# A change to a kernel

A Trainium2 kernel in Tile. Each change is traced through the code before it is run; then its result is given, and at the end why.

## The inputs

From the reference program:

~~~python
D_MODEL = 1024
BATCH = 1
SEQ = 1024
DEPTH = 1
PLE_DIM = 256
HEAD_DIM = 64
DIFF_HEADS = 4
DIFF_QK = 2 * HEAD_DIM
DIFF_V = 2 * HEAD_DIM
DIFF_WIDTH = DIFF_HEADS * DIFF_V
DIL_HEADS = 8
DIL_WIDTH = DIL_HEADS * HEAD_DIM
DIL_PATTERNS = ((128, 1), (512, 4), (2048, 16))
MIX_WIDTH = DIFF_WIDTH + DIL_WIDTH
Q_BLOCK = 128
NORM_EPS = 1e-6
MASK_VALUE = -1e30
IN_SPLIT_SIZES = (
    DIFF_HEADS * DIFF_QK,
    DIFF_HEADS * DIFF_QK,
    DIFF_WIDTH,
    DIL_WIDTH,
    DIL_WIDTH,
    DIL_WIDTH,
    MIX_WIDTH,
)
IN_WIDTH = sum(IN_SPLIT_SIZES)
IN_SPLIT_IDX = tuple(int(v) for v in np.cumsum(IN_SPLIT_SIZES)[:-1])
kernel_name = "hymba_diff_dilated_alibi_ple_encoder"
_drawn_inputs = setup_inputs
def setup_inputs(seed: int = 0) -> dict:
    key = jax.random.key(seed)
    ks = jax.random.split(key, 20)
    f32 = jnp.float32
    def gain(k, n):
        return 1.0 + 0.02 * jax.random.normal(k, (DEPTH, n), f32)
    return {
        "x": jax.random.normal(ks[0], (BATCH, SEQ, D_MODEL), f32),
        "p": jax.random.normal(ks[1], (DEPTH, BATCH, SEQ, PLE_DIM), f32),
        "mix_norm_g": gain(ks[2], D_MODEL),
        "w_in": jax.random.normal(ks[3], (DEPTH, D_MODEL, IN_WIDTH), f32) * D_MODEL ** -0.5,
        "diff_q_norm_g": gain(ks[4], HEAD_DIM),
        "diff_k_norm_g": gain(ks[5], HEAD_DIM),
        "lambda_q1": 0.1 * jax.random.normal(ks[6], (DEPTH, HEAD_DIM), f32),
        "lambda_k1": 0.1 * jax.random.normal(ks[7], (DEPTH, HEAD_DIM), f32),
        "lambda_q2": 0.1 * jax.random.normal(ks[8], (DEPTH, HEAD_DIM), f32),
        "lambda_k2": 0.1 * jax.random.normal(ks[9], (DEPTH, HEAD_DIM), f32),
        "diff_sub_norm_g": gain(ks[10], DIFF_V),
        "dil_q_norm_g": gain(ks[11], HEAD_DIM),
        "dil_k_norm_g": gain(ks[12], HEAD_DIM),
        "w_out": jax.random.normal(ks[13], (DEPTH, MIX_WIDTH, D_MODEL), f32) * MIX_WIDTH ** -0.5,
        "ple_norm_g": gain(ks[14], D_MODEL),
        "w_ple_gate": jax.random.normal(ks[15], (DEPTH, D_MODEL, D_MODEL), f32) * D_MODEL ** -0.5,
        "w_ple_proj": jax.random.normal(ks[16], (DEPTH, PLE_DIM, D_MODEL), f32) * PLE_DIM ** -0.5,
    }
def setup_inputs(seed=0):
    import zlib
    import numpy as np
    out = dict(_drawn_inputs(seed))
    spreads = {}
    factors = {'mix_norm_g': 4.633,
     'diff_q_norm_g': 8.0,
     'diff_k_norm_g': 8.0,
     'lambda_q1': 7.445,
     'lambda_k2': 8.0,
     'diff_sub_norm_g': 24.464,
     'dil_q_norm_g': 8.0,
     'dil_k_norm_g': 8.0,
     'ple_norm_g': 200.0,
     'p': 3.675,
     'w_ple_gate': 5.254,
     'w_ple_proj': 3.681}
    for name, (base, spread) in spreads.items():
        noise = np.random.default_rng([zlib.crc32(name.encode()), seed]).standard_normal(out[name].shape)
        drawn = base * np.exp(spread * noise) if base else spread * noise
        out[name] = __import__('jax').numpy.asarray(drawn.astype(out[name].dtype))
    for name, factor in factors.items():
        out[name] = (out[name] * factor).astype(out[name].dtype)
    return out
~~~

## The kernel

This version passes the check below. Parts that the changes do not touch are left out, as marked.

~~~python
from contextlib import ExitStack
import concourse.bass as bass
import concourse.tile as tile
from concourse import mybir
from concourse.masks import make_identity
from concourse._compat import with_exitstack
F32 = mybir.dt.float32
F32R = mybir.dt.float32r
F16 = mybir.dt.float16
I32 = mybir.dt.int32
AF = mybir.ActivationFunctionType
ALU = mybir.AluOpType
AX = mybir.AxisListType
PSUM = bass.MemoryType.PSUM
DRAM = bass.MemoryType.DRAM
P = 128
S = 1024
D = 1024
NT = 8
EPS = 1e-6
LAM_INIT = 0.2
# ... lines 22 to 37 stand in the diff
@with_exitstack
def tile_hybrid_layer(ctx: ExitStack, tc, xT, w_att, w_z, w_o, w_g, w_p, pT, vec, lamv, tdil, tdiff, outT):
    nc = tc.nc
    V, A, G, T = nc.vector, nc.scalar, nc.gpsimd, nc.tensor
    cst = ctx.enter_context(tc.tile_pool(name="cst", bufs=1, reuse_waits="tile"))
    drm = ctx.enter_context(tc.tile_pool(name="drm", bufs=1, space=DRAM))
    small = ctx.enter_context(tc.tile_pool(name="small", bufs=2, reuse_waits="tile"))
# ... lines 45 to 49 left out
    A.dma_start(vec_sb, vec)
    lam_sb = cst.tile([P, 4, 64], F32, name="lam_sb")
    A.dma_start(lam_sb.rearrange("p a b -> p (a b)"), lamv.broadcast_to([P, 256]))
# ... lines 53 to 60 left out
    V.reduce_sum(lsum, lprod, axis=AX.X)
    A.activation(lsum, lsum, AF.Exp)
# ... lines 63 to 67 left out
        V.tensor_scalar(out=y.bitcast(I32), in0=a.bitcast(I32), scalar1=1, scalar2=None, op0=ALU.arith_shift_right)
        V.tensor_scalar(out=y.bitcast(I32), in0=y.bitcast(I32), scalar1=-1.0, scalar2=float(0x5F3759DF), op0=ALU.mult, op1=ALU.add)
        for _ in range(steps):
# ... lines 71 to 73 left out
    qk_d = {n: drm.tile([2, 4, P, S], F32, name=f"{n}_d") for n in ("bq", "bk", "dq", "dk")}
    bv_d = drm.tile([S, 8, 128], F32, name="bv_d")
    dv_d = drm.tile([S, 4, 256], F32, name="dv_d")
    zs_d = drm.tile([4, P, S], F32, name="zs_d")
    rs_d = drm.tile([NT, P], F32, name="rs_d")
    st_d = drm.tile([4, 8, S], F32, name="st_d")
    f_d = drm.tile([2, 8, S], F32, name="f_d")
    sub_d = drm.tile([4, NT, P], F32, name="sub_d")
    def split(hi, lo, src, engine=None):
        A.copy(hi, src)
        (engine or V).tensor_sub(lo, src, hi.bitcast(F32))
    def pool(name, bufs=1, **kw):
# ... lines 86 to 92 stand in the diff
    def qk_scale(n):
        return {"bq": qgain[:, 0:1], "dq": qgain[:, 1:2], "bk": vec_sb[:, C_BK : C_BK + 1], "dk": vec_sb[:, C_DK : C_DK + 1]}[n]
    def qk_factor(n, ss, g):
        fac = small.tile([P, NT, g], F32, tag="fac", name=f"fac_{n}")
        tmp = small.tile([P, NT, g], F32, tag="factmp", name=f"factmp_{n}")
        ssn = small.tile([P, NT, g], F32, tag="facs", name=f"facs_{n}")
        V.tensor_mul(ssn, ss, r2[:, :, None].broadcast_to([P, NT, g]))
        V.tensor_scalar(out=ssn, in0=ssn, scalar1=1.0 / 64, scalar2=EPS, op0=ALU.mult, op1=ALU.add)
        newton(fac, ssn, tmp)
        V.tensor_mul(fac, fac, rstd[:, :, None].broadcast_to([P, NT, g]))
        return fac
    with ExitStack() as pa:
# ... lines 105 to 110 stand in the diff
            wr = wp.tile([P, 512], F32, tag="wraw", bufs=6, name=f"wr_{c}_{d}")
            nc.sync.dma_start(wr, w_att[d * P : (d + 1) * P, c * 512 : (c + 1) * 512])
            wh = wp.tile([P, 512], F32R, tag="whi", bufs=13, name=f"wh_{c}_{d}")
            wl = wp.tile([P, 512], F32R, tag="wlo", bufs=13, name=f"wl_{c}_{d}")
            split(wh, wl, wr)
            return wh, wl
        def mm3(ps, t, d, w):
            ts_ = slice(t * P, (t + 1) * P)
# ... lines 119 to 121 left out
        def finish_bv(t, ps):
            vt = ap_.tile([P, 8, 2, 64], F32R, tag="vt", bufs=4, name=f"vt_{t}")
            psv = ps.rearrange("p (h w) -> p h w", h=8)
            A.activation(vt[:, :, 0, :], psv, AF.Copy, scale=rstd[:, t : t + 1])
            V.scalar_tensor_tensor(out=vt[:, :, 1, :], in0=psv, scalar=rstd[:, t : t + 1], in1=vt[:, :, 0, :].bitcast(F32), op0=ALU.mult, op1=ALU.subtract)
            nc.sync.dma_start(bv_d[t * P : (t + 1) * P].rearrange("t h w -> t (h w)"), vt.rearrange("p h a w -> p (h a w)").bitcast(F32))
        def qk_raw(c, t, ps, ss):
            raw = ap_.tile([P, 512], F32, tag="raw", bufs=9, name=f"raw_{c}_{t}")
            A.copy(raw, ps)
            sq = ap_.tile([P, 512], F32, tag="sq", bufs=2, name=f"sq_{c}_{t}")
            G.tensor_mul(sq, raw, raw)
            V.reduce_sum(ss[:, t, :], sq.rearrange("p (g w) -> p g w", g=8), axis=AX.X)
            return raw
        def qk_finish(c, raws, ss):
# ... lines 136 to 138 left out
            for half in range(2):
                hi = ap_.tile([P, 4, 512], F32R, tag="qkhi", name=f"hi_{n}_{half}")
                lo = ap_.tile([P, 4, 512], F32R, tag="qklo", name=f"lo_{n}_{half}")
                for tt in range(4):
                    t = 4 * half + tt
                    raw = raws[t]
                    rv = raw.rearrange("p (g w) -> p g w", g=8)
                    G.tensor_mul(rv, rv, fac[:, t, :, None].broadcast_to([P, 8, 64]))
                    tp = ps_t.tile([P, 4, P], F32, tag="t", name=f"tp_{n}_{t}")
                    for f in range(4):
                        T.transpose(tp[:, f, :], raw[:, f * P : (f + 1) * P], ident)
                    ts_ = slice(tt * P, (tt + 1) * P)
                    A.activation(hi[:, :, ts_], tp, AF.Copy, scale=gain)
                    V.scalar_tensor_tensor(out=lo[:, :, ts_], in0=tp, scalar=gain, in1=hi[:, :, ts_].bitcast(F32), op0=ALU.mult, op1=ALU.subtract)
                for s_, tl in enumerate((hi, lo)):
                    nc.sync.dma_start(qk_d[n][s_][:, :, half * 512 : half * 512 + 512].rearrange("f p t -> p f t"), tl.bitcast(F32))
        ps0 = [ps_mm.tile([P, 512], F32, tag="mm", name=f"mm_0_{t}") for t in range(6)]
        w0 = []
        for d in range(8):
            xt = ap_.tile([P, S], F32, tag="vt", bufs=4, name=f"xt_{d}")
            A.dma_start(xt, xT[d * P : (d + 1) * P, :])
            w0.append(w_tiles(0, d))
            g = vec_sb[:, C_G1 + d : C_G1 + d + 1]
            A.activation(h_hi[:, d, :], xt, AF.Copy, scale=g)
            V.scalar_tensor_tensor(out=h_lo[:, d, :], in0=xt, scalar=g, in1=h_hi[:, d, :].bitcast(F32), op0=ALU.mult, op1=ALU.subtract)
            if d == 0:
                A.activation(acc, xt, AF.Square)
            else:
                sqx = ap_.tile([P, S], F32, tag="vt", bufs=4, name=f"sqx_{d}")
                A.activation(sqx, xt, AF.Square)
                G.tensor_add(acc, acc, sqx)
            for t in range(6):
                mm3(ps0[t], t, d, w0[d])
        pst = ps_t.tile([P, 4, P], F32, tag="t", name="tp_ms")
# ... lines 173 to 177 left out
        V.tensor_scalar(out=ms, in0=pstf[:, 0:NT], scalar1=1.0 / D, scalar2=EPS, op0=ALU.mult, op1=ALU.add)
        newton(rstd, ms, mst)
        V.tensor_mul(r2, rstd, rstd)
        pst2 = ps_t.tile([P, 4, P], F32, tag="t", name="tp_rs")
# ... lines 182 to 184 left out
        nc.sync.dma_start(rs_d, rrow)
        w_next = w0
        for c in range(3):
# ... lines 188 to 191 left out
            for t in range(NT):
# ... lines 193 to 200 left out
                else:
                    raws.append(qk_raw(c, t, ps, ss))
                if t == 5 and c < 2:
                    w_next = [w_tiles(c + 1, d) for d in range(8)]
            if c < 2:
# ... lines 206 to 215 stand in the diff
            for c in range(6):
                n, part = ("dq", "dk", "dv")[c // 2], c % 2
                col = 1536 + c * 256
                wt = []
                for b in range(4):
                    wr = wp.tile([P, 2, 256], F32, tag="wraw", bufs=3, name=f"w2r_{c}_{b}")
                    nc.sync.dma_start(wr, w_att[b * 256 : (b + 1) * 256, col : col + 256].rearrange("(a p) n -> p a n", p=P))
                    wh = wp.tile([P, 2, 256], F32R, tag="whi", bufs=6, name=f"w2h_{c}_{b}")
                    wl = wp.tile([P, 2, 256], F32R, tag="wlo", bufs=6, name=f"w2l_{c}_{b}")
                    split(wh, wl, wr)
                    wt.append((wh, wl))
# ... lines 227 to 230 left out
                for tp_ in range(4):
                    ps = ps_m.tile([P, 2, 256], F32, tag="m", name=f"mm2_{c}_{tp_}")
                    for a in range(2):
                        ts_ = slice((2 * tp_ + a) * P, (2 * tp_ + a + 1) * P)
# ... lines 235 to 239 left out
                    if n == "dv":
                        vt = ap_.tile([P, 2, 2, 2, P], F32R, tag="vt", bufs=2, name=f"vt2_{c}_{tp_}")
                        for a in range(2):
                            t = 2 * tp_ + a
                            psv = ps[:, a, :].rearrange("p (h w) -> p h w", h=2)
                            A.activation(vt[:, a, :, 0, :], psv, AF.Copy, scale=rstd[:, t : t + 1])
                            V.scalar_tensor_tensor(out=vt[:, a, :, 1, :], in0=psv, scalar=rstd[:, t : t + 1], in1=vt[:, a, :, 0, :].bitcast(F32), op0=ALU.mult, op1=ALU.subtract)
                        nc.sync.dma_start(dv_d[2 * tp_ * P : (2 * tp_ + 2) * P, 2 * part : 2 * part + 2, :].rearrange("(a p) h w -> p a (h w)", p=P), vt.rearrange("p a h l w -> p a (h l w)").bitcast(F32))
                    else:
                        raw = ap_.tile([P, 2, 256], F32, tag="raw", bufs=5, name=f"raw2_{c}_{tp_}")
                        A.copy(raw, ps)
                        sq = ap_.tile([P, 2, 256], F32, tag="sq", bufs=1, name=f"sq2_{c}_{tp_}")
                        G.tensor_mul(sq, raw, raw)
                        V.reduce_sum(ss[:, 2 * tp_ : 2 * tp_ + 2, :].rearrange("p a g -> p (a g)"), sq.rearrange("p a (g w) -> p (a g) w", g=4), axis=AX.X)
                        raws.append(raw)
                    yield
                if n != "dv":
                    gain = qk_scale(n)
                    fac = qk_factor(f"{n}{part}", ss, 4)
                    if n == "dq":
# ... lines 260 to 262 left out
                    for half in range(2):
                        hi = ap_.tile([P, 2, 512], F32R, tag="qkhi", name=f"hi2_{c}_{half}")
                        lo = ap_.tile([P, 2, 512], F32R, tag="qklo", name=f"lo2_{c}_{half}")
                        for b in range(2):
                            tp_ = 2 * half + b
                            raw = raws[tp_]
                            rv = raw.rearrange("p a (g w) -> p (a g) w", g=4)
                            G.tensor_mul(rv, rv, fac[:, 2 * tp_ : 2 * tp_ + 2, :].rearrange("p a g -> p (a g)")[:, :, None].broadcast_to([P, 8, 64]))
                            tp = ps_t.tile([P, 2, 2, P], F32, tag="t", name=f"tp2_{c}_{tp_}")
                            for f in range(2):
                                for a in range(2):
                                    T.transpose(tp[:, f, a, :], raw[:, a, f * P : (f + 1) * P], ident)
                            tv = tp.rearrange("p f a w -> p f (a w)")
                            ts_ = slice(b * 256, (b + 1) * 256)
                            A.activation(hi[:, :, ts_], tv, AF.Copy, scale=gain)
                            V.scalar_tensor_tensor(out=lo[:, :, ts_], in0=tv, scalar=gain, in1=hi[:, :, ts_].bitcast(F32), op0=ALU.mult, op1=ALU.subtract)
                        for s_, tl in enumerate((hi, lo)):
                            nc.sync.dma_start(qk_d[n][s_][2 * part : 2 * part + 2, :, half * 512 : half * 512 + 512].rearrange("f p t -> p f t"), tl.bitcast(F32))
                    yield
        nt_, ct_ = {}, {}
        def load_head(h):
            ft, rows = h // 2, slice(64 * (h % 2), 64 * (h % 2) + 64)
            qn = bp.tile([P, S], F32R, tag="qn", name=f"qn_{h}")
            kn = bp.tile([P, 2, S + 128], F32R, tag="kn", name=f"kn_{h}")
            nc.sync.dma_start(qn.bitcast(F32), qk_d["bq"][:, ft, rows, :])
            for s_ in range(2):
                nc.sync.dma_start(kn[:, s_, 64 : 64 + S].bitcast(F32), qk_d["bk"][s_, ft, rows, :][None].broadcast_to([2, 64, S]))
            G.memset(kn[:, :, 0:64].bitcast(F32), 0.0)
            G.memset(kn[:, :, S + 64 : S + 128].bitcast(F32), 0.0)
            vn = bp.tile([P, 9, P], F32R, tag="vn", name=f"vn_{h}")
            G.memset(vn[0:64, 0, :].bitcast(F32), 0.0)
            G.memset(vn[64:128, 8, :].bitcast(F32), 0.0)
# ... lines 295 to 301 left out
            G.tensor_copy(qc, qn.bitcast(F32).rearrange("p (j r) -> p r j", r=4))
            for s_ in range(2):
                KCOPY.tensor_copy(kc[:, s_], kn[:, s_, 64 : 64 + S].bitcast(F32).rearrange("p (j r) -> p r j", r=4))
# ... lines 305 to 310 left out
        def soft(ps, tabs, h, kind, idx, name):
            sp = bp.tile([P, 2, 256], F32, tag="sp", bufs=4, name=name)
            for a in range(2):
# ... lines 314 to 316 left out
                A.activation(sp[:, a, :], sp[:, a, :], AF.Exp, bias=nm, scale=-1.0, accum_out=stats[:, 2 * kind + 1, col : col + 1])
            return sp
        def split_pt(ps, nb, name, zero=None):
            ph = bp.tile([P, 4, P], F32R, tag="ph", bufs=3, name=f"ph_{name}")
            pl = bp.tile([P, 4, P], F32R, tag="pl", bufs=3, name=f"pl_{name}")
            if zero is not None:
                G.memset(ph[:, zero, :].bitcast(F32), 0.0)
                G.memset(pl[:, zero, :].bitcast(F32), 0.0)
            split(ph[:, nb, :], pl[:, nb, :], ps[:, nb, :])
            return ph, pl
        def fold(h, ps, cols, dsts, name):
            own = slice(64 * (h % 2), 64 * (h % 2) + 64)
            other = slice(64 - 64 * (h % 2), 128 - 64 * (h % 2))
            tmp = bp.tile([P, 512], F32, tag="fold", bufs=2, name=name)
            A.copy(tmp[own, cols], ps[other, cols])
            for dst, cs in dsts:
                V.tensor_add(dst, ps[own, cs], tmp[own, cs])
        def group1(h):
            qn, kn, vn, tb = nt_[h]
            own = slice(64 * (h % 2), 64 * (h % 2) + 64)
            oo = bp.tile([P, S], F32, tag="os", bufs=2, name=f"oo1_{h}")
            e = {}
            po = None
            for u in range(5):
                if u < 4:
                    ps = ps_s.tile([P, 2, 256], F32, tag="s", name=f"s1_{h}_{u}")
                    for a in range(2):
                        q = 2 * u + a
                        for s_ in range(2):
                            T.matmul(ps[:, a, :], qn[:, q * P : (q + 1) * P], kn[:, s_, q * P : q * P + 256], start=(s_ == 0), stop=(s_ == 1))
                    tabs = [tb[:, o : o + 256] for o in (256 if u == 0 else 0, 512 if u == 3 else 0)]
                    e[u] = soft(ps, tabs, h, 0, 2 * u, f"e1_{h}_{u}")
                pt = ps_t.tile([P, 4, P], F32, tag="t", name=f"t1_{h}_{u}")
                if u > 0:
                    T.transpose(pt[:, 0, :], e[u - 1][:, 1, 128:256], ident)
                if u < 4:
                    T.transpose(pt[:, 1, :], e[u][:, 0, 0:128], ident)
                    T.transpose(pt[:, 2, :], e[u][:, 0, 128:256], ident)
                    T.transpose(pt[:, 3, :], e[u][:, 1, 0:128], ident)
                nb = slice(1, 4) if u == 0 else slice(0, 1) if u == 4 else slice(0, 4)
                ph, pl = split_pt(pt, nb, f"1_{h}_{u}", 0 if u == 0 else 1 if u == 4 else None)
                for a in range(2 if u < 4 else 1):
                    j = 2 * u + a
                    if j % 3 == 0:
                        po = ps_o.tile([P, 512], F32, tag="o", name=f"o1_{h}_{j}")
                    cs = slice((j % 3) * P, (j % 3) * P + 256)
                    for i, part in enumerate((ph, pl)):
                        T.matmul(po[:, cs], vn[:, j, :], part[:, 2 * a : 2 * a + 2, :], start=(j % 3 == 0 and i == 0), stop=(j % 3 == 2 and i == 1), skip_group_check=True)
                    if j == 2:
                        fold(h, po, slice(128, 512), [(oo[own, 0:384], slice(128, 512))], f"f1_{h}_0")
                    elif j == 5:
                        extra = bp.tile([P, 2, P], F32, tag="extra", bufs=1, name=f"extra_{h}")
                        fold(h, po, slice(0, 512), [(oo[own, 384:768], slice(128, 512)), (extra[own, 0, :], slice(0, 128))], f"f1_{h}_1")
                        G.tensor_add(oo[own, 256:384], oo[own, 256:384], extra[own, 0, :])
                    elif j == 8:
                        fold(h, po, slice(0, 384), [(oo[own, 768:1024], slice(128, 384)), (extra[own, 1, :], slice(0, 128))], f"f1_{h}_2")
                        G.tensor_add(oo[own, 640:768], oo[own, 640:768], extra[own, 1, :])
            nc.sync.dma_start(o_d[0, h // 2, own, :], oo[own])
        def group2(h):
            qc, kc, vc, tb = ct_[h]
            own = slice(64 * (h % 2), 64 * (h % 2) + 64)
            oo = bp.tile([P, S], F32, tag="os", bufs=2, name=f"oo2_{h}")
            for r in range(4):
                ps = ps_s.tile([P, 2, 256], F32, tag="s", name=f"s2_{h}_{r}")
                for a in range(2):
                    for s_ in range(2):
                        T.matmul(ps[:, a, :], qc[:, r, a * P : (a + 1) * P], kc[:, s_, r, :], start=(s_ == 0), stop=(s_ == 1))
                e = soft(ps, [tb[:, 896 - a * P : 1152 - a * P] for a in range(2)], h, 1, 2 * r, f"e2_{h}_{r}")
                pt = ps_t.tile([P, 4, P], F32, tag="t", name=f"t2_{h}_{r}")
                for a in range(2):
                    for kt in range(2):
                        T.transpose(pt[:, 2 * kt + a, :], e[:, a, kt * P : (kt + 1) * P], ident)
                ph, pl = split_pt(pt, slice(0, 4), f"2_{h}_{r}")
                if r % 2 == 0:
                    po = ps_o.tile([P, 512], F32, tag="o", name=f"o2_{h}_{r}")
                cs = slice((r % 2) * 256, (r % 2) * 256 + 256)
                n = 0
                for kt in range(2):
                    for part in (ph, pl):
                        T.matmul(po[:, cs], vc[:, r, kt, :], part[:, 2 * kt : 2 * kt + 2, :], start=(n == 0), stop=(n == 3))
                        n += 1
                if r % 2 == 1:
                    fold(h, po, slice(0, 512), [(oo[own, (r - 1) * 256 : (r + 1) * 256], slice(0, 512))], f"f2_{h}_{r}")
# ... lines 400 to 429 stand in the diff
            return f_d[1].rearrange("h t -> (h t)").rearrange("(o r g j) -> o g r j", o=1, r=4, g=8)[:, h, :, half * P : half * P + P].broadcast_to([64, 4, P])
        def y_dil(i, half, zt):
            o = []
            for k in range(2):
                ot = zp.tile([P, 512], F32, tag="od", bufs=2, name=f"od{k}_{i}_{half}")
                fb = zp.tile([P, 512], F32, tag="fb", bufs=1, name=f"fb{k}_{i}_{half}")
# ... lines 436 to 442 left out
                G.tensor_mul(ot, ot, fb)
                o.append(ot)
            ov = o[0].rearrange("p (j r) -> p r j", r=4)
            G.tensor_add(ov, ov, o[1].rearrange("p (r j) -> p r j", r=4))
            G.tensor_mul(o[0], o[0], zt)
# ... lines 448 to 457 stand in the diff
            nxt = weights(Z_ORDER[0])
            yield
            for n, f in enumerate(Z_ORDER):
                hi, lo = nxt
                for h in range(2):
                    ps = ps_z.tile([P, 512], F32, tag="z", name=f"psz_{f}_{h}")
                    hs = slice(h * 512, h * 512 + 512)
                    for d in range(8):
                        T.matmul(ps, hi[:, d, :], h_hi[:, d, hs], start=(d == 0), stop=False)
                        yield
                        T.matmul(ps, hi[:, d, :], h_lo[:, d, hs], start=False, stop=False)
                        yield
                        T.matmul(ps, lo[:, d, :], h_hi[:, d, hs], start=False, stop=(d == 7))
# ... lines 471 to 474 left out
                    zr = zp.tile([P, 512], F32, tag="zr", bufs=1, name=f"zr_{f}_{h}")
                    if ZR_ACT:
                        A.copy(zr, ps)
                        G.tensor_mul(zr, zr, rb[:, hs])
                    else:
                        V.tensor_mul(zr, ps, rb[:, hs])
                    zt = zp.tile([P, 512], F32, tag="zt", bufs=1, name=f"zt_{f}_{h}")
                    A.activation(zt, zr, AF.Tanh, scale=0.5)
                    G.tensor_mul(zt, zt, zr)
                    G.tensor_add(zt, zt, zr)
                    if f < 4:
                        nc.sync.dma_start(zs_d[f, :, hs], zt)
                    else:
                        y_dil(f - 4, h, zt)
                    yield
# ... lines 490 to 496 stand in the diff
                nc.sync.dma_start(st_d[2 * a : 2 * a + 2].rearrange("k h (i p) -> (k h i) p", p=P), row)
            n = {}
            for k in range(4):
                n[k] = small.tile([P, 64], F32, tag=f"mrg{k}", bufs=1, name=f"mrg{k}")
                if k < 2:
# ... lines 502 to 514 left out
            A.activation(w[1], w[1], AF.Exp)
            A.activation(w[2], w[2], AF.Exp)
            V.tensor_mul(w[3], w[1], l1)
            V.tensor_mul(w[0], w[2], l2)
            V.tensor_add(w[3], w[3], w[0])
            V.reciprocal(w[3], w[3])
            f1 = small.tile([P, 64], F32, name="f1")
            f2 = small.tile([P, 64], F32, name="f2")
            V.scalar_tensor_tensor(out=nat(f1), in0=w[1], scalar=0.5, in1=w[3], op0=ALU.mult, op1=ALU.mult)
# ... lines 524 to 546 stand in the diff
        def z_part(n):
            for _ in range(n):
# ... lines 549 to 555 stand in the diff
        def scores(g, c):
            if not 0 <= g < 32:
                return
            hd, i = divmod(g, 8)
            maps, _, l0, _, _ = head(hd)
            qs, ks = maps[c]
            sp = bp.tile([P, S], F32, tag="ed", bufs=ED_BUFS, name=f"ed_{hd}_{i}_{c}")
            nm = small.tile([P, 2], F32, tag=f"nm{c}", name=f"nm_{hd}_{i}_{c}")
            for half in range(2):
                ps = ps_s.tile([P, 512], F32, tag="s", name=f"sd_{hd}_{i}_{c}_{half}")
                hs = slice(half * 512, half * 512 + 512)
                for s_ in range(2):
                    T.matmul(ps, qs[:, i * P : (i + 1) * P], ks[:, s_, hs], start=(s_ == 0), stop=(s_ == 1))
                off = (7 - i) * P + half * 512
                V.tensor_tensor_reduce(out=sp[:, hs], in0=ps, in1=td[:, off : off + 512], scale=4.0 ** -(hd + 1), scalar=BIG if half == 0 else nm[:, 0:1], op0=ALU.add, op1=ALU.min, accum_out=nm[:, half : half + 1])
            l = l0[:, i : i + 1] if c == 0 else small.tile([P, 1], F32, tag="dl1", name=f"l1_{hd}_{i}")
            A.activation(sp, sp, AF.Exp, bias=nm[:, 1:2], scale=-1.0, accum_out=l)
# ... lines 573 to 581 left out
        def turn(g, b):
            if not 0 <= g < 32:
                return
            k, qo = g // 2, slice((g % 2) * P, (g % 2) * P + P)
# ... lines 586 to 588 left out
            pt = ps_t.tile([P, 4, P], F32, tag="t", name=f"td_{g}_{b}")
            for j in range(4):
                T.transpose(pt[:, j, :], es[g, 0][0][:, (4 * b + j) * P : (4 * b + j + 1) * P], ident)
            split(ph[k, b][:, :, qo], pl[k, b][:, :, qo], pt)
        pos = {}
        def values(k, b):
# ... lines 595 to 597 left out
            vd = heads[hd][1][b]
# ... lines 599 to 601 left out
            for j in range(4):
                T.matmul(po, vd[:, j, 0, :], ph[k, b][:, j, :], start=(b == 0 and j == 0), stop=False)
                T.matmul(po, vd[:, j, 0, :], pl[k, b][:, j, :], start=False, stop=False)
                T.matmul(po, vd[:, j, 1, :], ph[k, b][:, j, :], start=False, stop=(b == 1 and j == 3))
            if b == 1:
                asb = bp.tile([P, 256], F32, tag="asb", bufs=2, name=f"asb_{k}")
                A.copy(asb, po)
                nc.sync.dma_start(a_d[hd, :, i * P : (i + 2) * P], asb)
                sq = bp.tile([P, 256], F32, tag="sqd", bufs=1, name=f"sqd_{k}")
                A.activation(sq, po, AF.Square)
                pos[k] = sq
        def sums(k):
            if not 0 <= k < 16:
# ... lines 615 to 621 stand in the diff
        facs = {}
        def factors(hd):
            _, _, l0, ssq, sub = heads[hd]
            V.tensor_mul(l0, l0, l0)
            V.tensor_scalar_mul(l0, l0, EPS)
            V.scalar_tensor_tensor(out=sub, in0=ssq, scalar=1.0 / 128, in1=l0, op0=ALU.mult, op1=ALU.add)
            fac = small.tile([P, 8], F32, tag="dfac", name=f"dfac_{hd}")
            tmp = small.tile([P, 8], F32, tag="dtmp", name=f"dtmp_{hd}")
            newton(fac, sub, tmp)
# ... lines 631 to 637 stand in the diff
            nc.sync.dma_start(sub_d[hd], row)
        def step(g):
            k = g // 2
            if g % 8 == 3 and g // 8 < 3:
                head(g // 8 + 1)
            scores(g + 1, 0)
            z_part(ZP[0])
            if g % 2 == 0:
                sums(k - 2)
# ... lines 647 to 656 stand in the diff
            turn(g, 0)
            turn(g, 1)
            if g in MERGE_AT:
                next(merge, None)
# ... lines 661 to 689 stand in the diff
                return t
            for i in range(4):
                split(y_hi[4 + i], y_lo[4 + i], load(f"av_d{i}", yd_d[i], 2), YD_ENG[i] == "G" and G)
            for hd in range(4):
                av = load(f"av{hd}", a_d[hd], 2)
                fb = load(f"fb{hd}", sub_d[hd : hd + 1].rearrange("o a b -> o (a b)").broadcast_to([P, S]), 1)
                eng = G if hd < YG else V
                if hd < YG:
                    G.tensor_scalar_mul(av, av, vec_sb[:, C_SUB : C_SUB + 1])
                    G.tensor_mul(av, av, fb)
                else:
# ... lines 701 to 729 stand in the diff
        def weights(src, f, nm):
            raw = wp.tile([P, 8, P], F32, tag="cw", bufs=2, name=f"cw_{nm}_{f}")
            nc.sync.dma_start(raw, src[f])
            hi = wp.tile([P, 8, P], F32R, tag="cwh", name=f"cwh_{nm}_{f}")
            lo = wp.tile([P, 8, P], F32R, tag="cwl", name=f"cwl_{nm}_{f}")
            split(hi, lo, raw)
            return hi, lo
        order = [4, 5, 6, 7, 0, 1, 2, 3]
        for f in range(8):
            hi, lo = weights(w_o, f, "o")
            for half in range(2):
                hs = slice(half * 512, half * 512 + 512)
                ps = ps_c.tile([P, 512], F32, tag="c", name=f"pso_{f}_{half}")
                for n, d in enumerate(order):
                    T.matmul(ps, hi[:, d, :], y_hi[d][:, hs], start=(n == 0), stop=False)
                    T.matmul(ps, hi[:, d, :], y_lo[d][:, hs], start=False, stop=False)
                    T.matmul(ps, lo[:, d, :], y_hi[d][:, hs], start=False, stop=(n == 7))
                xin = ep.tile([P, 512], F32, tag="xin", bufs=3, name=f"xin_{f}_{half}")
                A.dma_start(xin, xT[f * P : (f + 1) * P, hs])
                x1 = ep.tile([P, 512], F32, tag="x1", bufs=3, name=f"x1_{f}_{half}")
                V.tensor_add(x1, ps, xin)
                nc.sync.dma_start(x1_d[f, :, hs], x1)
                g = vec_sb[:, C_G2 + f : C_G2 + f + 1]
                A.activation(h2h[f][:, hs], x1, AF.Copy, scale=g)
                V.scalar_tensor_tensor(out=h2l[f][:, hs], in0=x1, scalar=g, in1=h2h[f][:, hs].bitcast(F32), op0=ALU.mult, op1=ALU.subtract)
                if f == 0:
                    A.activation(acc[:, hs], x1, AF.Square)
                else:
                    sq = ep.tile([P, 512], F32, tag="sq2", name=f"sq2_{f}_{half}")
                    A.activation(sq, x1, AF.Square)
                    G.tensor_add(acc[:, hs], acc[:, hs], sq)
# ... lines 761 to 766 left out
        V.tensor_scalar(out=ms, in0=pm, scalar1=1.0 / D, scalar2=EPS, op0=ALU.mult, op1=ALU.add)
        newton(rs2, ms, mst)
        pt = ps_m.tile([NT, P], F32, tag="m", name="pm3")
        T.transpose(pt, rs2, ident)
        row = small.tile([P, P], F32, tag="row", name="rrow2")[0:NT, :]
        V.tensor_copy(row, pt)
# ... lines 773 to 779 stand in the diff
                hs = slice(half * 512, half * 512 + 512)
                pl = ep.tile([P, 512], F32, tag="pl", name=f"pl_{f}_{half}")
                A.dma_start(pl, pl_d[f, :, hs])
                ps = ps_c.tile([P, 512], F32, tag="c", name=f"psg_{f}_{half}")
                for d in range(8):
                    T.matmul(ps, hi[:, d, :], h2h[d][:, hs], start=(d == 0), stop=False)
                    T.matmul(ps, hi[:, d, :], h2l[d][:, hs], start=False, stop=False)
                    T.matmul(ps, lo[:, d, :], h2h[d][:, hs], start=False, stop=(d == 7))
                x1 = ep.tile([P, 512], F32, tag="x1", bufs=3, name=f"x1b_{f}_{half}")
                A.dma_start(x1, x1_d[f, :, hs])
                gt = ep.tile([P, 512], F32, tag="gt", name=f"gt_{f}_{half}")
                V.tensor_mul(gt, ps, rb2[:, hs])
                A.activation(gt, gt, AF.Tanh, scale=0.5)
                V.scalar_tensor_tensor(out=gt, in0=gt, scalar=1.0, in1=pl, op0=ALU.add, op1=ALU.mult)
                G.tensor_add(gt, gt, x1)
                nc.sync.dma_start(outT[f * P : (f + 1) * P, hs], gt)
def _tables():
# ... lines 797 to 811 left out
    tdiff = np.abs(pi - y + 896).astype(np.float16)
    return tdil, tdiff
def _arrange(inputs):
# ... lines 815 to 827 left out
    tdil, tdiff = _tables()
    return {
# ... lines 830 to 834 left out
        "w_p": blocks(a["w_ple_proj"][0]),
        "pT": a["p"][0, 0].T,
# ... lines 837 to 839 left out
        "tdiff": tdiff,
    }
def kernel(**inputs):
# ... lines 843 to 849 left out
    for name, a in _arrange(inputs).items():
        a = _np.ascontiguousarray(a)
        arrays[f"in_{name}_dram"] = a
        args.append(nc.dram_tensor(f"in_{name}_dram", a.shape, _mybir.dt.from_np(a.dtype), kind="ExternalInput").ap())
    args.append(nc.dram_tensor("out_0_dram", (D, S), _mybir.dt.float32, kind="ExternalOutput").ap())
# ... lines 855 to 858 left out
~~~

## The check

Each version is built for the chip and then run in the instruction-level simulator with its race detector on. The run must end, and the outputs must be finite and agree with the reference within bounds. A version can fail by a data race, a semaphore race, a deadlock, NaN or inf, wrong values, a read of memory that it has not written, or a refusal by the build. The simulator fills memory that was never written with NaN and refuses most reads of bytes that still belong to an earlier tile. Tile gives a tile its slot at its first write; tiles of one tag take their slots in the order in which the code first writes them, while other ready work may be reordered; a deadlock over slots is found when the kernel is built.

## Change 1, to the kernel above

~~~diff
--- before.py
+++ after.py
@@ -22,16 +22,20 @@
 BIG = 3.0e38
 POOL_TILES = ()
 Z_RATE = 0.8
+PLE_ENG = "V"
 ED_BUFS = 5
+P_RATE = 2.2
+PLE_FIRST = True
+P_LATE = 150
 ZP = (4, 4, 4)
-Z_PRO = 12
+Z_PRO = 20
 Z_ORDER = (0, 4, 5, 6, 7, 1, 2, 3)
 MANUAL = {mybir.EngineType.PE}
 ZR_ACT = True
 Z_LATE = 0
 ROW_AT = 4
 YD_ENG = "GGGG"
-YG = 2
+YG = 0
 MERGE_AT = (0, 3)
 C_G1, C_G2, C_BQ, C_BK, C_DQ, C_DK, C_SUB = 0, 8, 16, 17, 18, 19, 20
 NVEC = 21
@@ -86,7 +90,6 @@
         return tc.tile_pool(name=name, bufs=bufs, reuse_waits="tile", **kw)
     stats = cst.tile([P, 4, 64], F32, name="stats")
     st_h = ExitStack()
-    ps_t = st_h.enter_context(pool("ps_t", 2, space=PSUM))
     hpool = st_h.enter_context(pool("hpool"))
     h_hi = hpool.tile([P, 8, S], F32R, name="h_hi")
     h_lo = hpool.tile([P, 8, S], F32R, name="h_lo")
@@ -105,6 +108,7 @@
         wp = pa.enter_context(pool("wp"))
         ap_ = pa.enter_context(pool("ap_"))
         ps_mm = pa.enter_context(pool("ps_mm", 6, space=PSUM))
+        ps_t = pa.enter_context(pool("ps_t1", 2, space=PSUM))
         acc = wp.tile([P, S], F32, name="acc")
         CH = ["bq", "bk", "bv"]
         def w_tiles(c, d):
@@ -206,10 +210,11 @@
                 qk_finish(c, raws, ss)
     o_d = drm.tile([2, 4, P, S], F32, name="o_d")
     with ExitStack() as pb:
+        ap_ = pb.enter_context(pool("ap2"))
         wp = pb.enter_context(pool("w2"))
-        ap_ = pb.enter_context(pool("ap2"))
         bp = pb.enter_context(pool("bp", side="right"))
         ps_m = pb.enter_context(pool("ps_m", 2, space=PSUM))
+        ps_t = pb.enter_context(pool("ps_t2", 2, space=PSUM))
         ps_s = pb.enter_context(pool("ps_s", 2, space=PSUM))
         ps_o = pb.enter_context(pool("ps_o", 2, space=PSUM))
         def proj():
@@ -400,30 +405,51 @@
             nc.sync.dma_start(o_d[1, h // 2, own, :], oo[own])
         fill = proj()
         def filler(k=1):
-            for _ in range(k):
-                next(fill, None)
+            with tc.high_priority(offset=-P_LATE):
+                for _ in range(k):
+                    next(fill, None)
         filler(1)
+        due = 0.0
         for h in range(8):
             load_head(h)
-            group1(h)
-            filler(2)
-            group2(h)
-            filler(2)
+            for group in (group1, group2):
+                group(h)
+                due += P_RATE
+                filler(int(due))
+                due -= int(due)
         for _ in fill:
             pass
     a_d = drm.tile([4, P, S], F32, name="a_d")
     yd_d = drm.tile([4, P, S], F32, name="yd_d")
     pl_d = drm.tile([8, P, S], F32, name="pl_d")
     with ExitStack() as pb:
+        zw = pb.enter_context(pool("zw"))
+        lp = pb.enter_context(pool("lp"))
         zp = pb.enter_context(pool("zp", 2))
-        lp = pb.enter_context(pool("lp"))
         bp = pb.enter_context(pool("cp", side="right"))
-        ps_z = pb.enter_context(pool("ps_z", 1, space=PSUM))
+        ps_z = pb.enter_context(pool("ps_z", 2, space=PSUM))
+        ps_t = pb.enter_context(pool("ps_t3", 2, space=PSUM))
         ps_s = pb.enter_context(pool("ps_s3", 3, space=PSUM))
         ps_o = pb.enter_context(pool("ps_o3", 1, space=PSUM))
-        ps_x = pb.enter_context(pool("ps_x", 1, space=PSUM))
+        td = lp.tile([P, 1920], F16, tag="td", bufs=1, name="td")
+        nc.sync.dma_start(td, tdiff)
+        def load_map(hd, c):
+            rows = slice(64 * c, 64 * c + 64)
+            qs = lp.tile([P, S], F32R, tag="qs", bufs=3, name=f"qs_{hd}_{c}")
+            ks = lp.tile([P, 2, S], F32R, tag="ks", bufs=3, name=f"ks_{hd}_{c}")
+            nc.sync.dma_start(qs.bitcast(F32), qk_d["dq"][:, hd, rows, :])
+            for s_ in range(2):
+                nc.sync.dma_start(ks[:, s_, :].bitcast(F32), qk_d["dk"][s_, hd, rows, :][None].broadcast_to([2, 64, S]))
+            return qs, ks
+        def load_diff(hd):
+            maps = [load_map(hd, 0)]
+            maps.append(load_map(hd, 1))
+            vd = [lp.tile([P, 4, 2, P], F32R, tag="vd", bufs=3, name=f"vd_{hd}_{b}") for b in range(2)]
+            for b in range(2):
+                nc.sync.dma_start(vd[b].rearrange("p j a w -> p j (a w)").bitcast(F32), dv_d[b * 512 : (b + 1) * 512, hd, :].rearrange("(j p) w -> p j w", p=P))
+            return maps, vd
+        loads = {0: load_diff(0)}
         rb = zp.tile([P, S], F32, tag="rb", bufs=1, name="rb")
-        nc.sync.dma_start(rb, rs_d.rearrange("(o a) b -> o (a b)", o=1).broadcast_to([P, S]))
         def f_row(k, h, half):
             if k == 0:
                 return f_d[0, h : h + 1, half * 512 : half * 512 + 512].broadcast_to([64, 512])
@@ -448,10 +474,10 @@
             nc.sync.dma_start(yd_d[i, :, half * 512 : half * 512 + 512], o[0])
         def zpath():
             def weights(f):
-                raw = zp.tile([P, 8, P], F32, tag="zraw", bufs=1, name=f"zraw_{f}")
+                raw = zw.tile([P, 8, P], F32, tag="zraw", bufs=1, name=f"zraw_{f}")
                 A.dma_start(raw, w_z[f])
-                hi = zp.tile([P, 8, P], F32R, tag="zhi", name=f"zhi_{f}")
-                lo = zp.tile([P, 8, P], F32R, tag="zlo", name=f"zlo_{f}")
+                hi = zw.tile([P, 8, P], F32R, tag="zhi", bufs=2, name=f"zhi_{f}")
+                lo = zw.tile([P, 8, P], F32R, tag="zlo", bufs=2, name=f"zlo_{f}")
                 A.copy(hi, raw)
                 G.tensor_sub(lo, raw, hi.bitcast(F32))
                 return hi, lo
@@ -490,7 +516,7 @@
         def merge_dil():
             sv = stats.rearrange("p a c -> p (a c)")
             for a in range(2):
-                pt = ps_x.tile([P, P], F32, tag="x", name=f"pstat_{a}")
+                pt = ps_s.tile([P, P], F32, tag="s", name=f"pstat_{a}")
                 T.transpose(pt, sv[:, a * P : (a + 1) * P], ident)
                 row = small.tile([P, P], F32, tag="row", name=f"srow_{a}")
                 V.tensor_copy(row, pt)
@@ -524,23 +550,6 @@
             V.scalar_tensor_tensor(out=cls(f2), in0=w[2], scalar=0.5, in1=w[3], op0=ALU.mult, op1=ALU.mult)
             nc.sync.dma_start(f_d[0].rearrange("h (c x) -> (h c) x", x=64), f1)
             nc.sync.dma_start(f_d[1].rearrange("h t -> (h t)").rearrange("(r q j) -> q r j", r=4, j=16), f2.rearrange("p (r j) -> p r j", r=4))
-        td = lp.tile([P, 1920], F16, tag="td", bufs=1, name="td")
-        nc.sync.dma_start(td, tdiff)
-        def load_map(hd, c):
-            rows = slice(64 * c, 64 * c + 64)
-            qs = lp.tile([P, S], F32R, tag="qs", bufs=3, name=f"qs_{hd}_{c}")
-            ks = lp.tile([P, 2, S], F32R, tag="ks", bufs=3, name=f"ks_{hd}_{c}")
-            nc.sync.dma_start(qs.bitcast(F32), qk_d["dq"][:, hd, rows, :])
-            for s_ in range(2):
-                nc.sync.dma_start(ks[:, s_, :].bitcast(F32), qk_d["dk"][s_, hd, rows, :][None].broadcast_to([2, 64, S]))
-            return qs, ks
-        def load_diff(hd):
-            maps = [load_map(hd, 0)]
-            maps.append(load_map(hd, 1))
-            vd = [lp.tile([P, 4, 2, P], F32R, tag="vd", bufs=3, name=f"vd_{hd}_{b}") for b in range(2)]
-            for b in range(2):
-                nc.sync.dma_start(vd[b].rearrange("p j a w -> p j (a w)").bitcast(F32), dv_d[b * 512 : (b + 1) * 512, hd, :].rearrange("(j p) w -> p j w", p=P))
-            return maps, vd
         zgen = zpath()
         merge = merge_dil()
         heads, es, ph, pl = {}, {}, {}, {}
@@ -549,7 +558,7 @@
                 next(zgen, None)
         def head(hd):
             if hd not in heads:
-                maps, vd = load_diff(hd)
+                maps, vd = loads.pop(hd, None) or load_diff(hd)
                 l0, ssq, sub = (small.tile([P, 8], F32, tag=f"d{n}", name=f"{n}_{hd}") for n in ("l0", "ssq", "sub"))
                 heads[hd] = maps, vd, l0, ssq, sub
             return heads[hd]
@@ -615,7 +624,7 @@
                 return
             hd, i = divmod(2 * k, 8)
             ssq = heads[hd][3]
-            pss = ps_x.tile([P, 2], F32, tag="x", name=f"pss_{k}")
+            pss = ps_s.tile([P, 2], F32, tag="s", name=f"pss_{k}")
             for a in range(2):
                 T.matmul(pss[:, a : a + 1], pos[k][:, a * P : (a + 1) * P], ones, start=True, stop=True)
             V.tensor_copy(ssq[:, i : i + 2], pss)
@@ -631,7 +640,7 @@
             V.tensor_scalar_mul(fac, fac, 0.5 * (1.0 - LAM_INIT))
             facs[hd] = fac
         def row_out(hd):
-            pt = ps_x.tile([8, P], F32, tag="x", name=f"pfac_{hd}")
+            pt = ps_s.tile([8, P], F32, tag="s", name=f"pfac_{hd}")
             T.transpose(pt, facs[hd], ident)
             row = small.tile([P, P], F32, tag="row", name=f"frow_{hd}")[0:NT, :]
             V.tensor_copy(row, pt)
@@ -647,10 +656,10 @@
                 values(k - 1, 0)
                 if g >= 10 and (g - 10) % 8 == 0:
                     factors((g - 10) // 8)
+                if g >= 12 and (g - 12) % 8 == 0:
+                    row_out((g - 12) // 8)
             else:
                 values(k - 1, 1)
-                if g >= 11 and (g - 11) % 8 == 0:
-                    row_out((g - 11) // 8)
             combine(g)
             scores(g + 1, 1)
             z_part(ZP[1])
@@ -661,29 +670,52 @@
             z_part(ZP[2])
         with tc.manual_schedule(engines=MANUAL):
             next(zgen)
-            head(0)
+            nc.sync.dma_start(rb, rs_d.rearrange("(o a) b -> o (a b)", o=1).broadcast_to([P, S]))
             z_part(Z_PRO)
             scores(0, 0)
             scores(0, 1)
-            for g in range(36):
+            for g in range(37):
                 step(g)
             z_part(1000)
     st_h.close()
     x1_d = drm.tile([8, P, S], F32, name="x1_d")
     r2_d = drm.tile([NT, P], F32, name="r2_d")
     with ExitStack() as pc:
-        wp = pc.enter_context(pool("wcp", 2))
-        yf_pool = pc.enter_context(pool("yfp", side="right"))
+        yp = pc.enter_context(pool("yp"))
+        wp = pc.enter_context(pool("wcp", 2, side="right"))
+        ep = pc.enter_context(pool("ep", 2, side="right"))
+        xp = pc.enter_context(pool("x1p", side="right"))
+        ps_p = pc.enter_context(pool("ps_p", 1, space=PSUM))
         ps_c = pc.enter_context(pool("ps_c", 6, space=PSUM))
-        ps_p = pc.enter_context(pool("ps_p", 1, space=PSUM))
         ps_m = pc.enter_context(pool("ps_m4", 1, space=PSUM))
-        py = ExitStack()
-        yd_pool = py.enter_context(pool("ydp"))
-        y_hi = [(yf_pool if f < 4 else yd_pool).tile([P, S], F32R, name=f"y_hi{f}") for f in range(8)]
-        y_lo = [(yf_pool if f < 4 else yd_pool).tile([P, S], F32R, name=f"y_lo{f}") for f in range(8)]
+        y_hi, y_lo = {}, {}
+        for f in (4, 5, 6, 7, 0, 1, 2, 3):
+            y_hi[f] = yp.tile([P, S], F32R, name=f"y_hi{f}")
+            y_lo[f] = yp.tile([P, S], F32R, name=f"y_lo{f}")
         with ExitStack() as ys:
             pp = ys.enter_context(pool("pp"))
             sp = ys.enter_context(pool("ysp"))
+            for half in range(2):
+                hs = slice(half * 512, half * 512 + 512)
+                pr = pp.tile([P, 2, 512], F32, tag="pr", name=f"pr{half}")
+                p_hi = pp.tile([P, 2, 512], F32R, tag="p_hi", name=f"p_hi{half}")
+                p_lo = pp.tile([P, 2, 512], F32R, tag="p_lo", name=f"p_lo{half}")
+                A.dma_start(pr, pT[:, hs].rearrange("(a p) t -> p a t", p=P))
+                split(p_hi, p_lo, pr, PLE_ENG == "G" and G)
+                for f in range(8):
+                    wr = pp.tile([P, 2, P], F32, tag="wpr", bufs=2, name=f"wpr_{f}_{half}")
+                    A.dma_start(wr, w_p[f])
+                    whi = pp.tile([P, 2, P], F32R, tag="wph", bufs=2, name=f"wph_{f}_{half}")
+                    wlo = pp.tile([P, 2, P], F32R, tag="wpl", bufs=2, name=f"wpl_{f}_{half}")
+                    split(whi, wlo, wr, PLE_ENG == "G" and G)
+                    ps = ps_p.tile([P, 512], F32, tag="p", name=f"psp_{f}_{half}")
+                    for d in range(2):
+                        T.matmul(ps, whi[:, d, :], p_hi[:, d, :], start=(d == 0), stop=False)
+                        T.matmul(ps, whi[:, d, :], p_lo[:, d, :], start=False, stop=False)
+                        T.matmul(ps, wlo[:, d, :], p_hi[:, d, :], start=False, stop=(d == 1))
+                    o = pp.tile([P, 512], F32, tag="plo", bufs=2, name=f"plo_{f}_{half}")
+                    A.mul(o, ps, 0.5)
+                    nc.sync.dma_start(pl_d[f, :, hs], o)
             def load(nm, src, bufs):
                 t = sp.tile([P, S], F32, tag=nm[:2], bufs=bufs, name=nm)
                 nc.sync.dma_start(t, src)
@@ -701,29 +733,6 @@
                     V.scalar_tensor_tensor(out=av, in0=av, scalar=vec_sb[:, C_SUB : C_SUB + 1], in1=fb, op0=ALU.mult, op1=ALU.mult)
                 eng.tensor_mul(av, av, load(f"zs{hd}", zs_d[hd], 2))
                 split(y_hi[hd], y_lo[hd], av, eng)
-            for half in range(2):
-                hs = slice(half * 512, half * 512 + 512)
-                pr = pp.tile([P, 2, 512], F32, tag="pr", name=f"pr{half}")
-                p_hi = pp.tile([P, 2, 512], F32R, tag="p_hi", name=f"p_hi{half}")
-                p_lo = pp.tile([P, 2, 512], F32R, tag="p_lo", name=f"p_lo{half}")
-                A.dma_start(pr, pT[:, hs].rearrange("(a p) t -> p a t", p=P))
-                split(p_hi, p_lo, pr, G)
-                for f in range(8):
-                    wr = pp.tile([P, 2, P], F32, tag="wpr", bufs=2, name=f"wpr_{f}_{half}")
-                    A.dma_start(wr, w_p[f])
-                    whi = pp.tile([P, 2, P], F32R, tag="wph", bufs=2, name=f"wph_{f}_{half}")
-                    wlo = pp.tile([P, 2, P], F32R, tag="wpl", bufs=2, name=f"wpl_{f}_{half}")
-                    split(whi, wlo, wr, G)
-                    ps = ps_p.tile([P, 512], F32, tag="p", name=f"psp_{f}_{half}")
-                    for d in range(2):
-                        T.matmul(ps, whi[:, d, :], p_hi[:, d, :], start=(d == 0), stop=False)
-                        T.matmul(ps, whi[:, d, :], p_lo[:, d, :], start=False, stop=False)
-                        T.matmul(ps, wlo[:, d, :], p_hi[:, d, :], start=False, stop=(d == 1))
-                    o = pp.tile([P, 512], F32, tag="plo", bufs=2, name=f"plo_{f}_{half}")
-                    A.mul(o, ps, 0.5)
-                    nc.sync.dma_start(pl_d[f, :, hs], o)
-        ep = pc.enter_context(pool("ep", 2, side="right"))
-        xp = pc.enter_context(pool("x1p", side="right"))
         h2h = [xp.tile([P, S], F32R, name=f"h2h{f}") for f in range(8)]
         h2l = [xp.tile([P, S], F32R, name=f"h2l{f}") for f in range(8)]
         acc = xp.tile([P, S], F32, name="acc2")
@@ -773,7 +782,6 @@
         nc.sync.dma_start(r2_d, row)
         rb2 = xp.tile([P, S], F32, name="rb2")
         nc.sync.dma_start(rb2, r2_d.rearrange("(o a) b -> o (a b)", o=1).broadcast_to([P, S]))
-        py.close()
         for f in range(8):
             hi, lo = weights(w_g, f, "g")
             for half in range(2):
~~~

### Trace

1. The diff, in order.
- Constants: `Z_PRO` 12→20, `YG` 2→0, new `PLE_ENG`, `P_RATE`, `P_LATE`; `PLE_FIRST` has no printed reader.
- `ps_t` leaves `st_h` and becomes `ps_t1`, `ps_t2`, `ps_t3`, two banks each.
- Phase B: `ap2` opens before `w2`; `filler` runs under `tc.high_priority(offset=-P_LATE)`; its rate is 2.2 per group.
- Phase C: new pool `zw`; `ps_z` 1→2; `ps_x` is gone and its tiles use tag "s" of `ps_s`; `td` and head 0's loads move up; the `rb` DMA moves down; `row_out` goes from odd g=11 to even g=12; the loop ends at 36.
- Phase D: `yp` holds all sixteen y tiles; `wcp`, `ep` and `x1p` open on the right before `pp` and `ysp`; the PLE block moves ahead of the y loads; `py` is gone.

2. PSUM banks. Phase A is 6+2 = 8. Phase B is 2+2+2+2 = 8. Phase C is 2+2+3+1 = 8. Phase D is 1+6+1 = 8. The core has 8 banks per partition, so each phase fits exactly.

3. Does any `ps_t` user lose its pool? Phase A's transposes follow the `ps_t1` line. `proj` and the groups run until `for _ in fill: pass`, inside `ps_t2`. `turn` runs inside `ps_t3`. The printed phase D transpose uses `ps_m`. The name is always bound to an open pool.

4. Can the delayed filler block the groups through tag "t"? Each `tp2` is written and then read by A and V before the next `yield`. Each group's `pt` is written and consumed by `split_pt` in the same trip. Raws need 4 of 5 slots. No accessor of an older "t" tile is coded after the first write that needs its slot, so lower priority delays work without making a cycle. The rate gives `due` 2.2, so 2 fillers; then 2.4, so 2; over 16 groups about 35. `next(fill, None)` tolerates exhaustion, and the drain completes the rest.

5. Tag "s" with three slots. `scores` writes two halves, each freed by its `V.tensor_tensor_reduce`. `pss` is freed by `V.tensor_copy(ssq[:, i : i + 2], pss)`, while `pstat` and `pfac` are freed by row copies. None of these copies needs a later PE instruction. With the PE in manual order, every slot wait points backwards. `ed` holds (g,0), (g,1), (g+1,0), then (g+1,1): four of five slots. No cycle appears here.

6. Does `row_out` still follow `factors`? At g=10, k=5, `sums(3)` finishes head 0 and `factors(0)` runs; `row_out(0)` comes at g=12. A middle trip is g=18 and g=20 for head 1. The last is g=34 with `sums(15)` and `factors(3)`, then g=36 with `row_out(3)`, which `range(37)` reaches. At g=36 `scores(37, 0)` and `sums(16)` meet printed guards. The guards of `values` and `combine` are left out, so nothing is claimed from them. `sub_d` rows 0 to 3 are all written before phase D.

7. Moved reads. `rb` is written after `next(zgen)`, which stops at the yield after `weights`, and before `z_part(Z_PRO)`; its readers follow a complete eight-d accumulation. `loads.pop(hd, None) or load_diff(hd)` returns a non-empty tuple for head 0. `load_map` and `td` are defined before `loads`.

8. Does the larger prologue make `y_dil` read `f_d` before the merge? Before the second `next(merge, None)` at g=3, the z steps are 20 + 3·12 + 8 = 64. Whether line 471 yields a third time per d is left out; with three yields per d, the third half completes after at least 72 steps. That reading keeps 64 below 72. With only two yields, the old 56 steps would already have passed the roughly 51 needed, so the passing version supports the three-yield reading.

9. PLE operands. `split(p_hi, p_lo, pr, PLE_ENG == "G" and G)` passes False, and `(engine or V)` selects V, with all operands in SBUF. `A.mul(o, ps, 0.5)` reads PSUM on ScalarE, which has PSUM access. `pl_d` is written for both halves and all f before the final loop. With `YG = 0`, the V branch runs for all heads and uses SBUF only. These are legal.

10. Phase C space. `zw` is 4+8+8 = 20 KiB. `lp` is 3.75 + 12 + 24 + 12 = 51.75 KiB. The `zw` bytes moved from `zp`, and `lp` keeps its own, so there is no growth here.

11. Phase D space, by pools open together while `ys` is open.
- `yp`: 16 tiles × 4096 B = 64 KiB.
- `wcp`: `cw`, `cwh`, `cwl`, two slots of 4 KiB each = 24 KiB.
- `ep`: `xin` 6, `x1` 6, `sq2` 4, `pl` 4, `gt` 4 = 24 KiB.
- `x1p`: `h2h` 32, `h2l` 32, `acc2` 4, `rb2` 4 = 72 KiB.
- `pp`: `pr`, `p_hi`, `p_lo` 12, weights 6, `plo` 4 = 22 KiB.
- `ysp`: `av` 8, `fb` 4, `zs` 8 = 20 KiB.
The sum is 64+24+24+72+22+20 = 226 KiB, before `cst` and `small`.

12. Is 226 KiB available? The Trainium skill's SBUF page gives 224 KiB active per partition, about 208 KiB usable after the descriptor scratch. The sum exceeds even the physical size.

13. Did the old order have the same overlap? No. `ep` and `x1p` were entered after the `ys` block. During `ys` the total was 24+32+32+22+20 = 130 KiB; afterwards it was 24+32+32+24+72 = 184 KiB. The new order enters those 96 KiB first, and the right-hand pools stay open through `ys`.

14. Could the late creation of `h2h` and `ep` tiles save it? They are created after `ys` closes, where 64+24+24+72 = 184 KiB would fit. That helps only if an open pool holds no space before its first tile. A tile's slot being bound at first write concerns slots inside a pool; it does not say that the pool's own region starts late. The Trainium skill does not say, so this remains the uncertainty.

15. Weighing. PSUM, slot order, moved reads and operands close. The one large fault is phase D: left 106 KiB plus right 120 KiB open at once, past the partition. If pools hold their regions while open, the build meets this before anything runs, on every schedule. The forecast is a refusal for lack of SBUF space; if region lifetimes are finer than pool scopes, the version would probably pass.

Verdict before the run: the build refuses it (chance of passing: 41 in 100).

### Result

The version was refused by the build.

~~~text
ValueError: Not enough space for pool "pp" with 22 kb per partition, max_allocated=0 in MemoryType.SB. There was 13.6875 kb per partition left
  Pool allocated at kernel.py:696
  line 864, in kernel: tile_hybrid_layer(tc, *args)
~~~

## Trying a fix

Steps 11 to 13 found this: `yp`, `wcp`, `ep` and `x1p` are open when "pp" asks for 22 of the 13.6875 kb left, and `ysp` wants 20 more. Deferring `ep` alone gives 37.6875, under 42. Deferring `x1p`, first used after `ys`, suffices.

~~~diff
--- before.py
+++ after.py
@@ -685,5 +685,4 @@
         wp = pc.enter_context(pool("wcp", 2, side="right"))
         ep = pc.enter_context(pool("ep", 2, side="right"))
-        xp = pc.enter_context(pool("x1p", side="right"))
         ps_p = pc.enter_context(pool("ps_p", 1, space=PSUM))
         ps_c = pc.enter_context(pool("ps_c", 6, space=PSUM))
@@ -734,4 +733,5 @@
                 eng.tensor_mul(av, av, load(f"zs{hd}", zs_d[hd], 2))
                 split(y_hi[hd], y_lo[hd], av, eng)
+        xp = pc.enter_context(pool("x1p", side="right"))
         h2h = [xp.tile([P, S], F32R, name=f"h2h{f}") for f in range(8)]
         h2l = [xp.tile([P, S], F32R, name=f"h2l{f}") for f in range(8)]
~~~

With `x1p` absent, 85.6875 kb are left for `pp` and `ysp`, which need 42. After `ys` closes, `x1p` returns to the set of four pools that already fitted with 13.6875 to spare. Its tiles may now overlap bytes of `pp` and `ysp`; their first writes wait for the earlier uses, all coded before, so no cycle follows. The hidden risk is phase B's delayed filler or phase C's manual order, never yet run. Chance of passing: 82 in 100.

The patched version passed the check.

The pass confirms that the 42 kb of `pp` and `ysp` fit once `x1p` is entered after `ys`, and that no further fault stops the check; the patched version was not run on a chip. The patch cures the fault for the check. It gives up the early entry of `x1p`, whose tiles may now wait for uses of `pp` and `ysp` on the same bytes. `wcp`, `ep` and the PLE order stay as changed.

## Why change 1 failed

The build gives each pool its SBUF space for as long as the pool is open, wherever its first tile stands in the code. The refusal bears this out: the space left at `pp` fits a count that includes `x1p`, although no `xp` tile is created before `ys` closes. In the passing kernel `ep` and `x1p` were entered only after that block, so their space and that of `pp` and `ysp` were never held together.

On a chip. The build refuses this version, so no program exists and nothing reaches a chip.

The trace in hindsight. Steps 11 to 13 decided it, and their sums hold. The refusal came at `pp`, so the 20 KiB of `ysp` was not needed to exceed the limit. Step 14 left open whether a pool holds space before its first tile; the message settles that it does. Step 8 rested on left-out lines 471 to 474 for its count of yields, and step 6 left the guards of `values` and `combine` unseen; both changes remain in the patched version, which passed. The trace named no second fault, and the run showed none.

To carry over. When a change moves a pool's `enter_context` above a scope that opens other pools, add up every pool then open, including those whose first tile is created only after that scope closes.
